# A change to a kernel

A Trainium2 kernel in raw Bass. Each change is traced through the code before it is run; then its result is given, and at the end why.

## The inputs

From the reference program:

~~~python
D_MODEL = 2048
BATCH = 1
SEQ = 512
DEPTH = 1
DEC_BATCH = 8
DEC_SEQ = 8
PAST_LEN = 2048
PAGE_SIZE = 128
ATT_WIDTH = D_MODEL // 2
SSM_WIDTH = D_MODEL - ATT_WIDTH
HEAD_DIM = 128
N_ATT_HEADS = ATT_WIDTH // HEAD_DIM
SSM_GROUP = 16
N_SSM_GROUPS = SSM_WIDTH // SSM_GROUP
SSM_STATE = 64
D_FF = 4 * D_MODEL
Q_BLOCK = 128
ALPHA = (2 * DEPTH) ** 0.25
BETA = (8 * DEPTH) ** -0.25
LN_EPS = 1e-5
N_MOD = 6
IN_COLS = 3 * ATT_WIDTH + N_ATT_HEADS + SSM_WIDTH
SCALE = HEAD_DIM ** -0.5
FORGET_BIAS_LO = 2.0
FORGET_BIAS_HI = 10.0
kernel_name = "fox_s5_parallel_heads_deepnorm_adaln_step"
~~~

The reference program's inputs, by name, type and shape:

~~~text
x_prompt: float32 [1, 512, 2048]
x_sample: float32 [8, 8, 2048]
c_prompt: float32 [1, 2048]
c_sample: float32 [8, 2048]
cache_k: float32 [1, 160, 128, 8, 128]
cache_v: float32 [1, 160, 128, 8, 128]
cache_logf: float32 [1, 160, 128, 8]
state_ssm_re: float32 [1, 8, 64, 64]
state_ssm_im: float32 [1, 8, 64, 64]
page_table: int32 [8, 16]
w_ada: float32 [1, 2048, 12288]
b_ada: float32 [1, 12288]
w_in: float32 [1, 2048, 4104]
b_f: float32 [1, 8]
w_o: float32 [1, 2048, 2048]
a_re: float32 [1, 64, 64]
a_im: float32 [1, 64, 64]
log_dt: float32 [1, 64]
b_re: float32 [1, 64, 64, 16]
b_im: float32 [1, 64, 64, 16]
c_re: float32 [1, 64, 16, 64]
c_im: float32 [1, 64, 16, 64]
d_skip: float32 [1, 64, 16]
w_glu: float32 [1, 64, 16, 32]
b_glu: float32 [1, 64, 32]
ln1_g: float32 [1, 2048]
ln1_b: float32 [1, 2048]
w_up: float32 [1, 2048, 8192]
w_down: float32 [1, 8192, 2048]
ln2_g: float32 [1, 2048]
ln2_b: float32 [1, 2048]
~~~

## The kernel

This version passes the check below. Parts that the changes do not touch are left out, as marked.

~~~python
import math
from contextlib import ExitStack
import concourse.bass as bass
from concourse import mybir
ALU = mybir.AluOpType
ACT = mybir.ActivationFunctionType
AX = mybir.AxisListType
F32 = mybir.dt.float32
F32R = mybir.dt.float32r
I32 = mybir.dt.int32
P = 128
D = 2048
KC = D // P
SEQ = 512
NB = 8
NQ = 8
NS = NB * NQ
NT = SEQ // P
# ... lines 19 to 26 left out
GC = 16
NST = 64
T = 8
NCH = SEQ // T
NJ = NCH + NB
GP = G // 2
# ... lines 33 to 48 left out
CW = 512
LAG = 3
class Own:
    def __init__(self, eng, sem):
        self.eng, self.sem, self.n = eng, sem, 0
    def __call__(self, ins):
        ins.then_inc(self.sem, 1)
        self.n += 1
        self.eng.wait_ge(self.sem, self.n)
# ... lines 58 to 61 left out
def program(nc, a, o):
    with ExitStack() as ctx:
# ... lines 64 to 71 left out
        REUSED = {"page0": ("ada_full0", 176), "page1": ("ada_full1", 176), "page2": ("ada_full2", 176),
# ... lines 73 to 78 left out
                  "d_const": ("hsel", 1), "totl": ("lf_e", 1), "offs": ("f_acc", 1), "D": ("lg", 1),
                  "D_out": ("v_out", 64), "exp": ("p_T", 32), "pt_t": ("p_t", 32), "pt_ev": ("kout", 8),
                  "o_n": ("kturn", 8), "o_T": ("tokT", 3), "o_ev": ("lfT", 1), "z2": ("lfo", 1),
                  "mix_hi": ("X_re", 16), "mix_lo": ("X_im", 16), "mix_lo_v": ("silu", 1), "x1": ("X_t", 16), "r_hi": ("X_T", 16),
                  "r_lo": ("s_acc", 16), "r_sq": ("S_ev", 16), "y_row": ("y_acc", 16), "y_out": ("gelu", 16),
                  "y_acc2": ("glu", 16), "qz0": ("gain", 1), "qz": ("powers", 1), "draw0": ("bb", 1),
# ... lines 85 to 91 stand in the diff
            return REUSED[name][1] if name in REUSED else 0
        def S(name):
            if name in REUSED:
                name = REUSED[name][0]
            if name not in sems:
                sems[name] = ctx.enter_context(nc.semaphore(name))
            return sems[name]
# ... lines 99 to 117 left out
        mv = const("mv", [P, 2])
# ... lines 119 to 124 left out
        soft = const("soft", [P, 8])
        pages = const("pages", [1, NB * PAGES], I32)
        pageid = const("pageid", [P, 1], I32)
        m8 = const("m8", [P, T])
# ... lines 129 to 147 left out
        u_d = scratch("u_d", (AW, T, NJ))
# ... lines 149 to 160 left out
        ust = at("ust", [P, 4, T, NCH], R0 + 53248)
# ... lines 162 to 197 left out
        def split_dve(e, g, gl):
            e.wait_ge(S("w_hi"), g + 1)
            nc.vector.tensor_tensor(wlo[gl % NW][:, :, :], rawt(g)[:, :, :],
                                    whi[gl % NW][:, :, :].bitcast(F32), ALU.subtract).then_inc(S("w_lo"), 1)
        def load_w(e, g, gl, src, first):
            if raw_before(g) is not None:
                e.wait_ge(S("w_lo"), raw_before(g) + 1)
            e.dma_start(rawt(g)[:, :, :], src.rearrange("(k p) n -> p k n", p=P)).then_inc(raw_count(g)[0], 16)
        def pe_chunk(e, c, g0, gl0, kinds, nk, hi, lo, sm, free, after=None, need=None, close=True, end=None,
                     tiles=range(TILES), where=bank):
            for gi in range(nk // GK if end is None else end):
                e.wait_ge(S("w_lo"), g0 + gi + 1)
                hw, lw = whi[(gl0 + gi) % NW], wlo[(gl0 + gi) % NW]
                for k2 in range(GK):
                    k = gi * GK + k2
                    for t in tiles:
# ... lines 214 to 219 left out
                        if t < NT and kinds == "w":
                            n = slice(t * P, t * P + P)
# ... lines 222 to 224 left out
                        elif t < NT:
                            n = slice(t * P, t * P + P)
# ... lines 227 to 238 left out
        def norm_dve(e, own, name, src, t, wait, rnd=0, dst=None, st=None):
# ... lines 240 to 244 left out
            if st is None:
                for i in range(4):
                    ins = nc.vector.bn_stats(stats[0:r, i, :], src[0:r, i * 512:i * 512 + 512])
                own(ins)
                st = stats[0:r, :, :]
            own(nc.vector.bn_aggr(mv[0:r, :], st.rearrange("p a b -> p (a b)")))
            nc.vector.tensor_scalar(rstd[0:r, 0:1], mv[0:r, 1:2], EPS, None, ALU.add).then_inc(S(name + "_var"), 1)
            e.wait_ge(S(name + "_std"), n)
            own(nc.vector.reciprocal(rstd[0:r, 1:2], rstd[0:r, 0:1]))
            dst = src[0:r, :] if dst is None else dst
            return nc.vector.tensor_scalar(dst, src[0:r, :], mv[0:r, 0:1], rstd[0:r, 1:2],
                                           ALU.subtract, ALU.mult)
# ... lines 257 to 262 left out
        def norm2_act(e, t, rnd):
            r = tile_rows(t)
            v = (rstd[0:r, 0:1], soft[0:r, 6:7])[rnd - 1]
# ... lines 266 to 270 left out
        def turn_pe(e, name, src, t, rnd=0, only=None):
            e.wait_ge(S(name + "_xn"), TILES * rnd + t + 1)
            for i, (tt, q) in enumerate(GROUPS):
# ... lines 274 to 278 left out
                if t < NT:
                    for b in range(4):
                        mm = nc.tensor.transpose(acc[:, b * P:b * P + P],
                                                 src[:, (4 * q + b) * P:(4 * q + b + 1) * P], ident[:, :])
                else:
                    for b in range(8):
                        mm = nc.tensor.transpose(acc[:, b * NS:b * NS + NS],
                                                 src[0:NS, (8 * q + b) * P:(8 * q + b + 1) * P], ident[0:NS, 0:NS])
                mm.then_inc(S(name + "_turn"), 1)
        def turn_keep(e, t):
            for i, (tt, q) in enumerate(GROUPS):
# ... lines 290 to 292 left out
                if t < NT:
                    dst, src = xv[:, 4 * q:4 * q + 4, t * P:t * P + P], ps[4 + 2 * (i % 2)][:, :].rearrange(
                        "p (k n) -> p k n", k=4)
                else:
                    dst, src = xsv[:, 8 * q:8 * q + 8, :], ps[4 + 2 * (i % 2)][:, :].rearrange("p (k n) -> p k n", k=8)
                nc.scalar.activation(dst, src, ACT.Copy).then_inc(S("a_val"), 1)
        def modulate(e, own, j):
# ... lines 300 to 306 left out
            ks = slice(4 * j, 4 * j + 4)
            shape = [P, 4, NB, NQ]
            v = xsv[:, ks, :].rearrange("p k (b q) -> p k b q", b=NB)
            sc = modT[:, KC + 4 * j:KC + 4 * j + 4, 1:1 + NB].unsqueeze(3).to_broadcast(shape)
            sh = modT[:, ks, 1:1 + NB].unsqueeze(3).to_broadcast(shape)
            own(nc.vector.tensor_tensor(v, v, sc, ALU.mult))
            nc.vector.tensor_tensor(v, v, sh, ALU.add).then_inc(S("m_val"), 1)
            for k in (4 * j + 1, 4 * j + 3):
                e.wait_ge(S("m_hi"), k + j + 1)
                nc.vector.tensor_tensor(xlo[:, k, :], xv[:, k, :], xhi[:, k, :].bitcast(F32),
                                        ALU.subtract).then_inc(S("m_low"), 1)
            e.wait_ge(S("m_hi"), 5 * j + 5)
            nc.vector.tensor_tensor(xsm[:, ks, NS:2 * NS], xsv[:, ks, :], xsm[:, ks, 0:NS].bitcast(F32),
                                    ALU.subtract).then_inc(S("m_low"), 1)
        def modulate_high(e, j):
# ... lines 322 to 325 left out
            ks = slice(4 * j, 4 * j + 4)
            nc.scalar.activation(xsm[:, ks, 0:NS], xsv[:, ks, :], ACT.Copy).then_inc(S("m_hi"), 1)
        def modulate_low(e, k):
            e.wait_ge(S("m_hi"), k + k // 4 + 1)
            nc.gpsimd.tensor_tensor(xlo[:, k, :], xv[:, k, :], xhi[:, k, :].bitcast(F32),
                                    ALU.subtract).then_inc(S("m_lo"), 1)
        def turn_rows(e, own, name, shift):
            for i, (t, q) in enumerate(GROUPS):
# ... lines 334 to 341 left out
                sh = modT[:, shift * KC + 8 * q:shift * KC + 8 * q + 8, 1:1 + NB]
                own(nc.vector.tensor_tensor(vv, ps[turn_bank(i)][:, :].rearrange("p (k b q) -> p k b q", k=8, b=NB),
                                            sc.unsqueeze(3).to_broadcast(shape), ALU.mult))
                nc.vector.tensor_tensor(vv, vv, sh.unsqueeze(3).to_broadcast(shape),
# ... lines 346 to 368 left out
        def turn_pool(e, name, i):
            e.wait_ge(S(name + "_hi"), i + 1)
            nc.gpsimd.tensor_tensor(turn_dst(i, 1), turn_src(i), turn_dst(i, 0).bitcast(F32),
                                    ALU.subtract).then_inc(S(name + "_lo"), 1)
# ... lines 373 to 403 left out
        def gate_dma(e, ev):
            kind, m = ev
# ... lines 406 to 432 left out
        def ada_event_pe(e, ev):
            kind, m = ev
            i = gate_index(m)
            if kind == "turn":
                e.wait_ge(S("ada_g"), m + 1)
                e.wait_ge(S("ada_m"), m)
                done = sum(1 for k in range(ADA1, m) if gate_index(k) is not None)
                if done:
                    e.wait_ge(S("gate_row"), done)
# ... lines 442 to 449 left out
        def ada_slot(e, x):
# ... lines 451 to 464 left out
            ev = ada_events(x)
# ... lines 466 to 480 left out
        def p_sp(e):
# ... lines 482 to 489 left out
            for i, src in enumerate([qs_d, o["k_sample"][0].rearrange("b q h d -> (b q) (h d)"), us_d]):
                e.dma_start(tok[:, i, :], src).then_inc(S("tok_in"), 16)
# ... lines 492 to 516 left out
        def p_pool(e):
# ... lines 518 to 522 left out
            for k in range(8):
                e.dma_start(u_d[k * P:k * P + P, :, NCH:NJ], usb[:, k, :, :]).then_inc(S("usb_out"), 16)
# ... lines 525 to 528 left out
            for t in range(NT):
                e.wait_ge(S("kout"), 2 * t + 2)
                e.dma_start(o["k_prompt"][0, 0, t * P:t * P + P].rearrange("s h d -> s (h d)"),
                            kout[t][:, :]).then_inc(S(f"k_out{t % 2}"), 16)
# ... lines 533 to 538 left out
            sh = [P, GP, GC]
# ... lines 540 to 549 left out
            e.wait_ge(S("cc"), 2)
            for i in range(2):
                done = ("Y_re", "Y_im")[i]
                for k in range(2):
                    gs = slice(GH * k, GH * k + GH)
                    sh = [P, GH, T, GC]
# ... lines 556 to 561 left out
                    nc.gpsimd.tensor_tensor(y, y, ytmp[:, :, :, :], (ALU.add, ALU.subtract)[i]).then_inc(S(done), 1)
                    e.wait_ge(S(done), k + 1)
        def p_pe(e):
# ... lines 565 to 601 left out
            def values(h):
                e.wait_ge(S("p_T"), 4 * h + 4)
                if h >= 1:
                    e.wait_ge(S("cc"), 2)
# ... lines 606 to 652 left out
        def p_dve(e):
# ... lines 654 to 665 left out
            nc.vector.tensor_tensor(nhl[lo, :], nraw[lo, :], nhl[lo, :].bitcast(F32), ALU.subtract).then_inc(
# ... lines 667 to 710 left out
        def p_act(e):
# ... lines 712 to 742 left out
            for h in range(H):
# ... lines 744 to 754 left out
                if h == 1:
                    for i in range(2):
# ... lines 757 to 759 left out
                        nc.scalar.activation(cc[:, i], cT, ACT.Copy, scale=(1.0, -1.0)[i]).then_inc(S("cc"), 1)
                if h == H - 1:
                    e.wait_ge(S("powers"), 1)
                    nc.scalar.activation(ps[3][:, :], PR[:, :, :, :].rearrange("p i g t -> p (i g t)"), ACT.Copy).then_inc(
                        S("prp"), 1)
# ... lines 765 to 767 left out
        zs_d = scratch("zs_d", (AW, T, NJ))
        GH = GP // 2
        NX = GP // 2
        Y = [at(f"Y{i}", [P, GP, T + 1, GC], W0 + 18432 * i) for i in range(2)]
        Sj = at("Sj", [P, NJ, 2, GP], W0 + 36864)
        ytmp = at("ytmp", [P, GH, T, GC], W0 + 36864)
# ... lines 774 to 778 left out
        Hd = at("Hd", [P, 2, GP, NJ], W0 + 92160)
        craw = at("craw", [P, 2, 4, P], W0 + 36864)
        Kst = at("Kst", [32, GP, T * GC], W0 + 92160)
# ... lines 782 to 784 left out
        Xn = [at(f"Xn{i}", [P, 2, 2, T, GC], W0 + (73728, 94208)[i]) for i in range(2)]
        XT = [at(f"XT{i}", [P, 4, P], W0 + 87552 + 2048 * i) for i in range(2)]
        xtmp = at("xtmp", [P, 2, T, GC], W0 + 121344)
        xtmp2 = at("xtmp2", [P, 2, T, GC], W0 + 119296)
        wbd = at("wbd", [P, 8, 2, P], W0 + 110592)
        zg = at("zg", [P, 8, T * NJ], W0 + 55296)
        Hst = at("Hst", [P, NCH + 1, 2, GP], R0 + 16384)
        bb = at("bb", [P, 2, GP, GC], W0 + 111104)
        bt = at("bt", [P, 2, GP, GC], W0 + 40960)
        cc = at("cc", [P, 2, GP, GC], W0 + 115200)
        Mb = [at(f"Mb{i}", [P, 8, P], R0 + 33280 + 4096 * i) for i in range(3)]
        P9 = at("P9", [P, T + 1, 2, GP], R0 + 49664)
        PR = at("PR", [P, 2, GP, T], R0 + 56064)
        hs = at("hs", [P, 2, NB, GP], R0 + 47616)
        prm = at("prm", [P, 16, GP], R0 + 51968)
        rt = at("rt", [P, 2, 2, GP], R0 + 54016)
# ... lines 801 to 809 left out
        L16 = at("L16", [P, 2, GP], R0 + 60416)
        L32 = at("L32", [P, 2, GP], R0 + 60672)
        h0r = at("h0r", [P, 2, 2, P], R0 + 16384)
        hout = at("hout", [P, 2, 3, P], W0 + 118784)
        zr = at("zr", [P, 8, T, NJ], R0 + 16384)
        XP = 8
        GLN = T * NJ // 2
# ... lines 817 to 822 left out
        GK0 = GW + NX - 2
# ... lines 824 to 878 left out
        def s_sp(e):
# ... lines 880 to 889 left out
            e.dma_start(kpad_d.rearrange("g c w -> (g c) w").rearrange("(p x) w -> p x w", p=P)[:, :, 0:112],
                        zt[:, :, :]).then_inc(S("k_out"), 16)
            for g in range(GW + 8, GR):
                adw_load(e, g)
            e.wait_ge(S("k_out"), 16)
            e.wait_ge(S("s_acc"), NX)
            e.wait_ge(S("X_im"), NX)
# ... lines 897 to 901 left out
            e.dma_start(kpad_d.rearrange("(gp r) c w -> (r c) gp w", r=2)[:, :, 112:240], Kst[:, :, :]).then_inc(
                S("k_out"), 16)
            e.wait_ge(S("ada_used"), NGC * ADA - 4)
            e.wait_ge(S("k_out"), 32)
            def z_store(q):
                e.wait_ge(S("gelu"), 4 * q + 4)
                for t in range(T):
# ... lines 909 to 915 left out
            for b in range(8):
# ... lines 917 to 920 left out
                for s in range(T):
                    w = (T - 1 - s) * GC
# ... lines 923 to 955 left out
        def s_pe(e):
# ... lines 957 to 967 left out
            def inputs(b):
# ... lines 969 to 971 left out
                if b >= 2:
                    e.wait_ge(S("S_ev"), b - 1)
# ... lines 974 to 982 left out
            for b in range(NX):
                if b + 1 < NX:
# ... lines 985 to 999 left out
            for b in range(8):
                if b >= 2:
                    e.wait_ge(S("K_ev"), b - 1)
                for q in range(4):
                    gp = 4 * b + q
                    acc = ps[6 + b % 2]
                    nc.tensor.matmul(acc[0:32, q * P:q * P + P], Kbd[:, 0, gp, :], Y[0][:, gp, 0:T, :], start=True,
# ... lines 1007 to 1009 left out
                    mm = nc.tensor.matmul(acc[0:32, q * P:q * P + P], Kbd[:, 1, gp, :], Y[1][:, gp, 0:T, :],
# ... lines 1011 to 1018 left out
            e.wait_ge(S("scan_end"), B("scan_end") + 1)
            for g in range(GR, GR + 4):
                adw_pe(e, g)
            e.wait_ge(S("ada_g"), ADA - 1)
            e.wait_ge(S("ada_m"), ADA - 1)
            def states():
                e.wait_ge(S("hs"), 1)
                for i in range(2):
                    for k in range(2):
                        nc.tensor.transpose(ps[0][:, (2 * i + k) * P:(2 * i + k + 1) * P],
# ... lines 1029 to 1035 stand in the diff
                if b >= 2:
                    e.wait_ge(S("gelu"), 2 * b - 2)
                for q in range(4):
                    gp = 4 * b + q
                    acc = [ps[2 + 2 * (b % 2) + r][:, q * NJ:q * NJ + NJ] for r in range(2)]
                    for r in range(2):
                        nc.tensor.matmul(acc[r], Mb[b % 3][:, 2 * q + r, :], U[:, 2 * gp + r, :], start=True,
                                         stop=False)
                    for i in range(2):
                        for r in range(2):
                            rp = slice(r * 64, r * 64 + 64)
                            mm = nc.tensor.matmul(acc[r], Y[i][rp, gp, 1:T + 1, :], Hd[rp, i, gp, :], start=False,
# ... lines 1048 to 1074 left out
                if b % 2 == 1 and b >= 3:
                    gates(b // 2 - 1)
            gates(3)
        def s_pool(e):
            own = owns["pool"]
            p_done(e)
            e.dma_start(pageid[:, :], a["page_table"].rearrange("b (k o) -> (b k) o", o=1)).then_inc(S("pageid"), 16)
# ... lines 1082 to 1089 stand in the diff
                                 a["cache_logf"][0].rearrange("n s h -> n (s h)"),
                                 bass.IndirectOffsetOnAxis(ap=pageid[:, 0:1], axis=0)).then_inc(S("lf_in"), 16)
            e.wait_ge(S("ada_used"), NGC * ADA)
            nc.gpsimd.memset(wbd[:, 4:8, :, :], 0.0).then_inc(S("wbd0"), 1)
            nc.gpsimd.memset(one[:, :], 1.0).then_inc(S("one"), 1)
            e.wait_ge(S("D"), B("D") + 1)
            e.dma_start(d_d[:, :, :], pre[:, :, :]).then_inc(S("D_out"), 16)
# ... lines 1097 to 1099 left out
        def x_part(e, own, b):
            gs = slice(2 * b, 2 * b + 2)
            sh = [P, 2, T, GC]
            side = b < XP
            tab = ps[3][:, :].rearrange("p (i g t) -> p i g t", i=2, g=GP) if side else PR
            pr, pi = (tab[:, k, gs, :].unsqueeze(3).to_broadcast(sh) for k in (0, 1))
            mid = [ps[2][:, i * 256:i * 256 + 256].rearrange("p (q t c) -> p q t c", q=2, t=T) if side else
                   (xtmp, xtmp2)[i][:, :, :, :] for i in (0, 1)]
            br, bi = (bb[:, k, gs, :].unsqueeze(2).to_broadcast(sh) for k in (0, 1))
# ... lines 1109 to 1117 left out
            nc.vector.tensor_tensor(xr_, xr_, mid[0], ALU.subtract).then_inc(S("X_re"), 1)
# ... lines 1119 to 1134 left out
        (LDT, ARE, AIM, ARD, ANG, MAG, RED, K0, SIN, COS, DEN, NR_, KRE, KIM, T1, T2) = (
            prm[:, i, :] for i in range(16))
        LR, LI = P9[:, 1, 0, :], P9[:, 1, 1, :]
        V = nc.vector
# ... lines 1139 to 1169 left out
        def prm_gain(e, own):
# ... lines 1171 to 1174 left out
            own(V.memset(P9[:, 0, 0, :], 1.0))
            own(V.memset(P9[:, 0, 1, :], 0.0))
# ... lines 1177 to 1185 left out
            own(V.tensor_tensor(KIM, KIM, T2, ALU.subtract))
            V.tensor_tensor(KIM, KIM, DEN, ALU.mult).then_inc(S("gain"), 1)
            e.wait_ge(S("gain"), 1)
        def prm_powers(e, own):
            for k in range(2, T + 1):
                sh = [P, 2, GP]
                V.tensor_tensor(rt[:, 0], P9[:, k - 1], LR.unsqueeze(1).to_broadcast(sh), ALU.mult)
                own(V.tensor_tensor(rt[:, 1], P9[:, k - 1], LI.unsqueeze(1).to_broadcast(sh), ALU.mult))
                V.tensor_tensor(P9[:, k, 0], rt[:, 0, 0], rt[:, 1, 1], ALU.subtract)
                own(V.tensor_tensor(P9[:, k, 1], rt[:, 0, 1], rt[:, 1, 0], ALU.add))
# ... lines 1196 to 1201 stand in the diff
            V.tensor_reduce(selj[:, :], ident[:, :].rearrange("p (j i) -> p i j", j=4), AX.X, ALU.add).then_inc(
                S("selj"), 1)
            e.wait_ge(S("bb"), 1)
            e.wait_ge(S("prp"), B("prp") + 1)
            x_part(e, own, 0)
            e.wait_ge(S("p_acc"), H - 1)
            x_part(e, own, 1)
            p_done(e)
            for b in range(2, NX):
# ... lines 1211 to 1216 left out
            e.wait_ge(S("Y_im"), 2)
            e.wait_ge(S("eye16"), 1)
            e.wait_ge(S("Kbd"), 1)
            dsh = [32, GP, 32]
            V.tensor_tensor(dd[:, :, :], ident[0:32, 0:32].unsqueeze(1).to_broadcast(dsh),
                            d32[:, :].unsqueeze(2).to_broadcast(dsh), ALU.mult).then_inc(S("s_prm"), 1)
# ... lines 1223 to 1299 stand in the diff
            own(V.tensor_tensor(hs[:, 0], hs[:, 0], Sj[:, NCH:NJ, 0, :], ALU.add))
            own(V.tensor_tensor(hs[:, 1], hs[:, 1], Sj[:, NCH:NJ, 1, :], ALU.add))
            hw = prm[:, 0:8, :]
            own(V.tensor_tensor(hw, h0[:, 1], l8i, ALU.mult))
            own(V.tensor_tensor(hs[:, 0], hs[:, 0], hw, ALU.subtract))
            own(V.tensor_tensor(hw, h0[:, 0], l8i, ALU.mult))
            V.tensor_tensor(hs[:, 1], hs[:, 1], hw, ALU.add).then_inc(S("hs"), 1)
            e.wait_ge(S("h_T"), 1)
            e.wait_ge(S("X_im"), NX)
# ... lines 1309 to 1319 left out
            V.tensor_tensor(pre[:, :, :], offs[:, :].unsqueeze(2).to_broadcast([P, H, PAGE]), pre[:, :, :],
                            ALU.subtract).then_inc(S("D"), 1)
# ... lines 1322 to 1329 left out
        def s_act(e):
            p_done(e)
            def state_inputs(b):
# ... lines 1333 to 1336 left out
                nc.scalar.activation(Sj[:, :, :, 2 * b:2 * b + 2].rearrange("p j i q -> p q i j"),
                                     ps[b % 2][:, 0:4 * NJ].rearrange("p (q i j) -> p q i j", q=2, i=2),
                                     ACT.Copy).then_inc(S("S_ev"), 1)
            for b in range(NX):
# ... lines 1341 to 1351 left out
            state_inputs(NX - 1)
            for b in range(8):
                e.wait_ge(S("K_acc"), b + 1)
                nc.scalar.activation(Kst[:, 4 * b:4 * b + 4, :], ps[6 + b % 2][0:32, :].rearrange(
                    "p (q w) -> p q w", q=4), ACT.Copy).then_inc(S("K_ev"), 1)
                if b in K_PART:
                    adw_part(e, K_PART[b])
                if b in K_MOD:
# ... lines 1360 to 1365 stand in the diff
            for i in range(2):
                nc.scalar.activation(Hd[:, i, :, 0:NCH].rearrange("p g (a b) -> p g a b", b=2)[:, :, :, 0],
                                     Hst[:, 0:NCH, i, :].rearrange("p (a b) g -> p g a b", b=2)[:, :, :, 0],
                                     ACT.Copy).then_inc(S("Hd"), 1)
            adw_part(e, ADA - 1)
            def sigmoids(q):
# ... lines 1372 to 1390 left out
        RING = 12
# ... lines 1392 to 1429 left out
        def cache_pages(e, ns):
            loads = page_list()
            e.wait_ge(S("pages_in"), 16)
            for n in ns:
# ... lines 1434 to 1437 left out
                if k < PAGES:
                    c = b * PAGES + k
                    r = e.value_load(pages[0:1, c:c + 1], min_val=0, max_val=NPOOL - 1)
                    dst, src = pg[n % RING][:, :], a[cache][0][bass.ds(r, 1)].rearrange("o p h d -> (o p) (h d)")
                else:
                    dst, src = pg[n % RING][0:NQ, :], o["v_sample"][0, b].rearrange("q h d -> q (h d)")
                e.dma_start(dst, src).then_inc(S(f"page{n % RING}"), 16)
# ... lines 1445 to 1448 left out
        def d_pool(e):
# ... lines 1450 to 1453 left out
            for r in (0, 32):
                own(nc.gpsimd.tensor_copy(
                    sel[r:r + H, :].rearrange("h (j x) -> h j x", j=4)[:, :, 0:2 * NQ].rearrange(
                        "h j (a q) -> h j a q", a=2),
                    ident[r:r + H, r:r + H].rearrange("h (a j) -> h j a", a=2).unsqueeze(3).to_broadcast(
# ... lines 1459 to 1474 left out
        def bias(e, b):
# ... lines 1476 to 1488 left out
            lo = slice(32, 32 + H)
            nc.gpsimd.tensor_tensor(dhl[lo, :], draw[lo, :], dhl[lo, :].bitcast(F32), ALU.subtract).then_inc(
                S("d_lo"), 1)
        def d_pe(e):
# ... lines 1493 to 1509 left out
            def score(i):
# ... lines 1511 to 1517 left out
                cols = slice(i % KG * 512, i % KG * 512 + 512)
# ... lines 1519 to 1525 left out
                if i % KG == KG - 1:
# ... lines 1527 to 1529 left out
                    cols = slice(b * NQ, b * NQ + NQ)
# ... lines 1531 to 1590 left out
        def kt_evac(e, i, odd):
            if i >= 2:
                e.wait_ge(S("s_done"), B("s_done") + i - 1)
            for h in range(odd, H, 2):
                e.wait_ge(S("kturn_d"), B("kturn_d") + H * i + h + 1)
                if odd:
# ... lines 1597 to 1619 left out
        def d_dve(e):
# ... lines 1621 to 1624 left out
            for half in range(2):
                hs4 = slice(4 * half, 4 * half + 4)
# ... lines 1627 to 1712 left out
        feps = at("feps", [P, 1], FIN0 + 160)
# ... lines 1714 to 1773 left out
        def f_sp(e):
# ... lines 1775 to 1783 left out
            for i, t in enumerate(FT):
                dst = (o["y_prompt"][0, t * P:t * P + P] if t < NT else o["y_sample"].rearrange("b q d -> (b q) d"))
                for half in range(2):
                    cs = slice(half * (D // 2), (half + 1) * (D // 2))
                    e.wait_ge(S("y_row"), B("y_row") + 2 * i + half + 1)
                    e.dma_start(dst[:, cs], yt[0:tile_rows(t), t, cs]).then_inc(S("out"), 16)
            e.wait_ge(S("out"), 32 * TILES)
        def stream(e, split, chunks, evac, after=None):
# ... lines 1792 to 1808 left out
        def last_low(e, x):
            e.wait_ge(S("w_hi"), FG + FS.index(x) + 1)
            nc.vector.tensor_tensor(FLO[x][:, :, :], raw[(FG + x) % NR][:, :, :], FHI[x][:, :, :].bitcast(F32),
                                    ALU.subtract).then_inc(S("w_lo"), 1)
# ... lines 1813 to 1816 left out
        def f_pool(e):
# ... lines 1818 to 1824 left out
            def rows_in(x):
# ... lines 1826 to 1829 left out
                for t in (TA, TB)[x // 4]:
                    src = x_p[t * P:t * P + P, cs] if t < NT else x_s[:, cs]
                    e.dma_start(xr[n % 2][t][0:tile_rows(t), :], src).then_inc(S(f"row_in{n % 2}"), 16)
# ... lines 1833 to 1844 left out
            e.dma_start(brow[1][:, :], a["ln1_b"][:, D // 2:].to_broadcast([P, D // 2])).then_inc(S("gb_in"), 16)
            e.dma_start(grow[:, :], a["ln1_g"].to_broadcast([P, D])).then_inc(S("gb_in"), 16)
            e.dma_start(brow[0][:, :], a["ln1_b"][:, 0:D // 2].to_broadcast([P, D // 2])).then_inc(S("gb_in"), 16)
# ... lines 1848 to 1869 left out
            def last_rows():
# ... lines 1871 to 1873 left out
                e.dma_start(g2row[0][:, :], gate_prompt(1, slice(0, D))).then_inc(S("g2_in"), 16)
                e.dma_start(g2row[1][0:NS, :], gate_sample(1, slice(0, D))).then_inc(S("g2_in"), 16)
                e.dma_start(grow2[:, :], a["ln2_g"].to_broadcast([P, D])).then_inc(S("last_in"), 16)
                e.dma_start(brow2[:, :], a["ln2_b"].to_broadcast([P, D])).then_inc(S("last_in"), 16)
            for f in range(NF):
# ... lines 1879 to 1882 left out
                for i, t in enumerate(RT):
                    e.wait_ge(S("r_hi"), B("r_hi") + 4 * f + i + 1)
                    nc.gpsimd.tensor_tensor(rlo[f % 2][:, t, :], rv[f % 2][:, t, :],
                                            rhi[f % 2][:, t, :].bitcast(F32), ALU.subtract).then_inc(S("r_lo"), 1)
        def mix_part(i, lo):
            if i < 4:
                ks = slice(4 * i, 4 * i + 4)
                dst = (xhi, xlo)[lo][:, ks, :]
# ... lines 1891 to 1894 left out
            dst = xsm[:, 8 * i - 32:8 * i - 24, lo * NS:lo * NS + NS]
# ... lines 1896 to 1898 left out
        def mix_high(e, parts):
            for i in parts:
                dst, src = mix_part(i, 0)
                nc.scalar.activation(dst, src, ACT.Copy).then_inc(S("mix_hi"), 1)
        def mix_low(e, eng, parts, done):
            for i in parts:
                e.wait_ge(S("mix_hi"), B("mix_hi") + i + 1)
                dst, src = mix_part(i, 1)
                eng.tensor_tensor(dst, src, mix_part(i, 0)[0].bitcast(F32), ALU.subtract).then_inc(S(done), 1)
# ... lines 1908 to 1910 left out
        def f_act(e):
# ... lines 1912 to 1927 left out
            def xn_act(t):
                r = tile_rows(t)
                e.wait_ge(S("a_nb"), t + 1)
                nc.scalar.activation(xn2[0:r, :], yt[0:r, t, :], ACT.Identity, scale=soft[0:r, 6:7],
                                     bias=soft[0:r, 7:8]).then_inc(S("a_xn"), 1)
# ... lines 1933 to 2010 left out
            def deviation(i):
                r = tile_rows(FT[i])
                e.wait_ge(S("fin_m"), B("fin_m") + i + 1)
                if i == 0:
                    e.wait_ge(S("feps"), B("feps") + 1)
# ... lines 2016 to 2018 left out
                nc.scalar.activation(fstd[0:r, i % 2:i % 2 + 1], fsq[0:r, i % 2:i % 2 + 1], ACT.Sqrt, scale=1.0 / D,
                                     bias=feps[0:r, :]).then_inc(S("fin_std"), 1)
# ... lines 2021 to 2146 left out
        def f_dve(e):
# ... lines 2148 to 2161 left out
            def ln1(t):
# ... lines 2163 to 2169 left out
                V.tensor_scalar(rstd[0:r, 0:1], mv[0:r, 1:2], EPS, None, ALU.add).then_inc(S("a_var"), 1)
# ... lines 2171 to 2181 left out
            def ln3(t):
# ... lines 2183 to 2190 left out
                V.tensor_scalar(soft[0:r, 6:7], soft[0:r, 5:6], EPS, None, ALU.add).then_inc(S("a_var"), 1)
# ... lines 2192 to 2243 left out
            def evac_f(ch):
# ... lines 2245 to 2264 left out
                for t in (3, 4, 0, 1, 2):
                    y = yt[0:tile_rows(t), t, cs]
                    src = ps[bank(t, c)][0:tile_rows(t), :]
# ... lines 2268 to 2271 left out
                    if f == NF - 2:
                        e.wait_ge(S("gated"), 4)
                        e.wait_ge(S("g2_in"), B("g2_in") + 32)
                        if t < 4:
                            v = x1g[t % 2][:, :]
                            V.tensor_tensor(v, src, g2row[0][:, cs], ALU.mult).then_inc(S(f"out{t}"), 1)
                            e.wait_ge(S(f"out{t}"), c + 1)
                            own(V.tensor_tensor(y, y, v, ALU.add))
                        else:
                            V.tensor_tensor(csm[:, :], csm[:, :], src, ALU.add).then_inc(S("csum"), 1)
# ... lines 2282 to 2295 left out
                V.tensor_copy(soft[:, 2:3], mv[:, 0:1]).then_inc(S("y_acc2"), 1)
            def split_f(g):
                if g in TURN_AT:
                    f = TURN_AT[g]
                    e.wait_ge(S("rs_hi"), f + 1)
                    V.tensor_tensor(rsm[f % 2][:, :, NS:], ps[bank(0, up_chunk(f))][:, 0:4 * NS].rearrange(
                        "p (k n) -> p k n", k=4), rsm[f % 2][:, :, 0:NS].bitcast(F32), ALU.subtract).then_inc(
# ... lines 2303 to 2314 left out
            V.memset(feps[:, :], EPS).then_inc(S("feps"), 1)
# ... lines 2316 to 2322 left out
            def last_sum(i, n):
# ... lines 2324 to 2327 left out
                src = ps[fin_bank(t, n)][0:r, :]
                if i == 0 and n == 0:
                    e.wait_ge(S("y_acc2"), B("y_acc2") + 4 * (NF - 1) - 1)
                if t == NT:
                    v = (csm, csu)[n % 2][:, :]
                    e.wait_ge(S("csf"), n + 1)
                    V.tensor_tensor(v, v, src, ALU.add).then_inc(S("fin_out"), 1)
# ... lines 2335 to 2338 left out
                    V.tensor_copy(soft[:, 2:3], mv[:, 0:1]).then_inc(S("fin_y"), 1)
# ... lines 2340 to 2344 left out
                V.tensor_tensor(v, src, g2row[0][:, cs], ALU.mult).then_inc(S("fin_out"), 1)
                e.wait_ge(S("fin_out"), 4 * i + n + 1)
                V.tensor_tensor(y, y, v, ALU.add).then_inc(S("fin_y"), 1)
            def centre(i):
# ... lines 2349 to 2357 left out
                V.scalar_tensor_tensor(znorm[i % 2][0:r, :], yt[0:r, t, :], fmean[0:r, i % 2:i % 2 + 1],
                                       grow2[0:r, :], ALU.add, ALU.mult).then_inc(S("fin_z"), 1)
            def finish(i):
# ... lines 2361 to 2363 left out
                e.wait_ge(S("fin_z"), B("fin_z") + i + 1)
# ... lines 2365 to 2414 left out
        def _(e):
            own = owns["pool"] = Own(e, S("pool_own"))
            def load_x(t):
# ... lines 2418 to 2421 left out
                src = x_p[t * P:t * P + P, :] if t < NT else x_s
                e.dma_start(xrow[t % 3][0:tile_rows(t), :], src).then_inc(S(f"x_in{t % 3}"), 16)
# ... lines 2424 to 2454 left out
            nc.gpsimd.tensor_tensor(wfl[:, :, 0:H], wfr[:, :, :], wfh[:, :, 0:H].bitcast(F32),
                                    ALU.subtract).then_inc(S("wf"), 1)
# ... lines 2457 to 2460 left out
            for c, (kind, col, half) in enumerate(PJ):
                hs = slice(half * CW, half * CW + CW)
                e.wait_ge(S("csum"), c + 1)
                dst = {"q": qs_d, "u": us_d, "k": o["k_sample"][0].rearrange("b q h d -> (b q) (h d)"),
                       "v": o["v_sample"][0].rearrange("b q h d -> (b q) (h d)")}[kind]
                e.dma_start(dst[:, hs], csum[c % 2][:, :]).then_inc(S(f"csum_out{c % 2}"), 16)
                if kind == "u":
                    for t in range(NT):
                        e.wait_ge(S(f"out{t}"), c + 1)
                        r0 = half * CW + t * P
                        e.dma_start(u_d[r0:r0 + P, :, 0:NCH], ust[:, t, :, :]).then_inc(S("ust_out"), 16)
# ... lines 2472 to 2484 left out
        def evac(c, t, eng, kind, half):
            src = ps[bank(t, c)]
            if kind in "qk":
                dst = (qT if kind == "q" else kT)[:, half * 4 + t, :]
            elif kind == "u":
                dst = ust[:, t, :, :]
                src = src[:, :].rearrange("p (j s) -> p s j", s=T)
            else:
                dst = vtok[:, t, half * CW:half * CW + CW]
            if kind != "u":
                src = src[:, :]
# ... lines 2496 to 2580 left out
        def _(e):
# ... lines 2582 to 2597 left out
            def ready(k):
                e.wait_ge(S("m_lo"), k // 2 + 1)
                e.wait_ge(S("m_low"), 3 * (k // 4) + 3)
# ... lines 2601 to 2628 left out
            done = 0
# ... lines 2630 to 2654 left out
            e.wait_ge(S("wf"), 1)
# ... lines 2656 to 2780 left out
    arrays, ins, outs = {}, {}, {}
# ... lines 2782 to 2784 left out
        ins[name] = nc.dram_tensor(f"in_{name}", x.shape, mybir.dt.from_np(x.dtype), kind="ExternalInput").ap()
# ... lines 2786 to 2790 left out
~~~

## The check

Each version is built for the chip and then run in the instruction-level simulator with its race detector on. The run must end, and the outputs must be finite and agree with the reference within bounds. A version can fail by a data race, a semaphore race, a deadlock, NaN or inf, wrong values, a read of memory that it has not written, or a refusal by the build. The simulator fills memory that was never written with NaN and refuses most reads of bytes that still belong to an earlier tile.

## Change 1, to the kernel above

~~~diff
--- before.py
+++ after.py
@@ -85,7 +85,7 @@
                   "raw_full3": ("k_out", 32), "raw_full4": ("zg_in", 64), "raw_full5": ("adb_full2", 816),
                   "p_sum": ("scT", 1), "selj": ("lf_l", 1), "x1_in": ("wf_in", 16), "g2_in": ("gb_in", 48), "fin_q": ("sig", 16),
                   "fin_std": ("s_prm", 1), "fin_m": ("K_ev", 8), "fin_s": ("K_acc", 8), "fin_y": ("m_val", 20),
-                  "fin_z": ("h_T", 1), "feps": ("wf", 1), "prp": ("cc", 2), "hst": ("cc", 3), "scan_end": ("cc", 4)}
+                  "fin_z": ("h_T", 1), "feps": ("wf", 1), "prp": ("cc", 2), "scan_in": ("m_low", 12), "hst_p": ("m_lo", 8), "hst": ("cc", 3), "scan_end": ("cc", 4)}
         sems = {}
         owns = {}
         def B(name):
@@ -1029,7 +1029,7 @@
                                             hs[:, i, 4 * k:4 * k + 4, :].rearrange("p b g -> p (b g)"), ident[:, :])
                     mm = nc.tensor.transpose(ps[1][0:GP, i * P:i * P + P], Hst[:, NCH, i, :], ident[:, :])
                 mm.then_inc(S("h_T"), 1)
-            e.wait_ge(S("Hd"), 4)
+            e.wait_ge(S("Hd"), 6)
             e.wait_ge(S("S_ev"), NX)
             def outputs(b):
                 e.wait_ge(S(f"M_in{b % 3}"), 128 * (b // 3) + 128)
@@ -1082,8 +1082,15 @@
             e.dma_start(pages[:, :], a["page_table"].rearrange("(o b) k -> o (b k)", o=1)).then_inc(S("pages_in"), 16)
             nc.gpsimd.memset(zt[:, :, :], 0.0).then_inc(S("zt"), 1)
             nc.gpsimd.memset(Kbd[:, :, :, :], 0.0).then_inc(S("Kbd0"), 1)
+            e.wait_ge(S("scan_in"), B("scan_in") + 1)
+            e.wait_ge(S("S_ev"), NX)
+            scan_states(own, nc.gpsimd, GQ, rq, "hst_p")
+            e.wait_ge(S("hst_p"), B("hst_p") + 1)
+            odd = scan_odd(own, nc.gpsimd, GQ, "hst_p")
             e.wait_ge(S("K_acc"), 8)
+            e.wait_ge(S("k_out"), 32)
             e.wait_ge(S("s_acc"), NX)
+            odd_out(nc.gpsimd, GQ, odd)
             nc.gpsimd.memset(wbd[:, 0:4, :, :], 0.0).then_inc(S("wbd0"), 1)
             e.wait_ge(S("pageid"), 16)
             e.indirect_dma_start(lfr[:, :, :].rearrange("p s h -> p (s h)"), None,
@@ -1196,6 +1203,61 @@
             for s in range(T):
                 ins = V.tensor_copy(PR[:, :, :, s], P9[:, T - 1 - s])
             ins.then_inc(S("powers"), 1)
+        GV, GQ = slice(0, 22), slice(22, GP)
+        rq = prm[:, 8:12, :].rearrange("p (a i) g -> p a i g", a=2)
+        def times(own, eng, dst, src, lr, li, tmp):
+            for i in (0, 1):
+                ins = eng.tensor_tensor(tmp[:, :, i], src[:, :, i], lr, ALU.mult)
+            own(ins)
+            own(eng.tensor_tensor(dst, dst, tmp, ALU.add))
+            for i in (0, 1):
+                ins = eng.tensor_tensor(tmp[:, :, i], src[:, :, 1 - i], li, ALU.mult)
+            own(ins)
+            eng.tensor_tensor(dst[:, :, 0], dst[:, :, 0], tmp[:, :, 0], ALU.subtract)
+            own(eng.tensor_tensor(dst[:, :, 1], dst[:, :, 1], tmp[:, :, 1], ALU.add))
+        def pairs(gs):
+            return (Sj[:, 0:NCH, :, gs].rearrange("p (a b) i g -> p a b i g", b=2)[:, :, b] for b in (0, 1))
+        def power(tab, n, gs):
+            return (tab[:, i, gs].unsqueeze(1).to_broadcast([P, n, gs.stop - gs.start]) for i in (0, 1))
+        def scan_states(own, eng, gs, r, done):
+            HC, HQ = NCH // 2, NCH // 4
+            ev, od = pairs(gs)
+            f8r, f8i = power(P9[:, T], HC, gs)
+            times(own, eng, od, ev, f8r, f8i, Hst[:, 33:33 + HC, :, gs])
+            o1, o3 = (Sj[:, 0:NCH, :, gs].rearrange("p (a b) i g -> p a b i g", b=4)[:, :, b] for b in (1, 3))
+            w16r, w16i = power(L16, HQ, gs)
+            times(own, eng, o3, o1, w16r, w16i, Hst[:, 33:33 + HQ, :, gs])
+            l32r, l32i = power(L32, 2, gs)
+            r = r[:, :, :, gs]
+            for j in range(0, NCH, 4):
+                eng.tensor_tensor(r[:, 0], Hst[:, j, :, gs], l32r, ALU.mult)
+                own(eng.tensor_tensor(r[:, 1], Hst[:, j, :, gs], l32i, ALU.mult))
+                own(eng.tensor_tensor(r[:, 0], r[:, 0], Sj[:, j + 3, :, gs], ALU.add))
+                eng.tensor_tensor(Hst[:, j + 4, 0, gs], r[:, 0, 0], r[:, 1, 1], ALU.subtract)
+                own(eng.tensor_tensor(Hst[:, j + 4, 1, gs], r[:, 0, 1], r[:, 1, 0], ALU.add))
+            h4, h2 = (Hst[:, 0:NCH, :, gs].rearrange("p (a b) i g -> p a b i g", b=4)[:, :, b] for b in (0, 2))
+            eng.tensor_tensor(h2[:, :, 0], h4[:, :, 0], w16r, ALU.mult)
+            eng.tensor_tensor(o3[:, :, 0], h4[:, :, 1], w16i, ALU.mult)
+            eng.tensor_tensor(h2[:, :, 1], h4[:, :, 1], w16r, ALU.mult)
+            own(eng.tensor_tensor(o3[:, :, 1], h4[:, :, 0], w16i, ALU.mult))
+            own(eng.tensor_tensor(h2, h2, o1, ALU.add))
+            own(eng.tensor_tensor(h2[:, :, 1], h2[:, :, 1], o3[:, :, 1], ALU.add))
+            eng.tensor_tensor(h2[:, :, 0], h2[:, :, 0], o3[:, :, 0], ALU.subtract).then_inc(S(done), 1)
+        def scan_odd(own, eng, gs, done):
+            ev, od = pairs(gs)
+            f8r, f8i = power(P9[:, T], NCH // 2, gs)
+            he, ho = (Hst[:, 0:NCH, :, gs].rearrange("p (a b) i g -> p a b i g", b=2)[:, :, b] for b in (0, 1))
+            eng.tensor_tensor(ho[:, :, 0], he[:, :, 0], f8r, ALU.mult)
+            eng.tensor_tensor(od[:, :, 0], he[:, :, 1], f8i, ALU.mult)
+            eng.tensor_tensor(ho[:, :, 1], he[:, :, 1], f8r, ALU.mult).then_inc(S(done), 1)
+            own(eng.tensor_tensor(od[:, :, 1], he[:, :, 0], f8i, ALU.mult))
+            own(eng.tensor_tensor(ho, ho, ev, ALU.add))
+            return ho, od
+        def odd_out(eng, gs, odd):
+            ho, od = odd
+            hodd = Hd[:, :, gs, 0:NCH].rearrange("p i g (a b) -> p i b a g", b=2)
+            eng.tensor_tensor(hodd[:, 1, 1], ho[:, :, 1], od[:, :, 1], ALU.add).then_inc(S("Hd"), 1)
+            eng.tensor_tensor(hodd[:, 0, 1], ho[:, :, 0], od[:, :, 0], ALU.subtract).then_inc(S("Hd"), 1)
         def s_dve(e):
             own = owns["dve"]
             V = nc.vector
@@ -1223,77 +1285,26 @@
             e.wait_ge(S("prm_T"), 2)
             nc.vector.tensor_copy(h0[:, :, :, :].rearrange("p i b g -> p (i b g)"), ps[2][:, :]).then_inc(
                 S("prm_ev"), 1)
+            own(V.memset(Hst[:, 0, :, :], 0.0))
+            sh = [P, 2, GP]
+            for dst, src in ((L16, P9[:, T]), (L32, L16)):
+                sr, si = (src[:, i, :].unsqueeze(1).to_broadcast(sh) for i in (0, 1))
+                V.tensor_tensor(rt[:, 0], src[:, :, :], sr, ALU.mult)
+                own(V.tensor_tensor(rt[:, 1], src[:, :, :], si, ALU.mult))
+                V.tensor_tensor(dst[:, 0], rt[:, 0, 0], rt[:, 1, 1], ALU.subtract)
+                own(V.tensor_tensor(dst[:, 1], rt[:, 0, 1], rt[:, 1, 0], ALU.add))
+            V.tensor_copy(soft[:, 0:1], mv[:, 0:1]).then_inc(S("scan_in"), 1)
+            e.wait_ge(S("scan_in"), B("scan_in") + 1)
             e.wait_ge(S("prm_ev"), 2)
             e.wait_ge(S("S_ev"), NX)
-            own(V.memset(Hst[:, 0, :, :], 0.0))
-            sh = [P, 2, GP]
-            l8r, l8i = (P9[:, T, i, :].unsqueeze(1).to_broadcast(sh) for i in (0, 1))
-            V.tensor_tensor(rt[:, 0], P9[:, T], l8r, ALU.mult)
-            own(V.tensor_tensor(rt[:, 1], P9[:, T], l8i, ALU.mult))
-            V.tensor_tensor(L16[:, 0], rt[:, 0, 0], rt[:, 1, 1], ALU.subtract)
-            own(V.tensor_tensor(L16[:, 1], rt[:, 0, 1], rt[:, 1, 0], ALU.add))
-            HC = NCH // 2
-            ev, od = (Sj[:, 0:NCH].rearrange("p (a b) i g -> p a b i g", b=2)[:, :, b] for b in (0, 1))
-            full = [P, HC, GP]
-            f8r, f8i = (P9[:, T, i, :].unsqueeze(1).to_broadcast(full) for i in (0, 1))
-            tmp = Hst[:, 33:33 + HC]
-            for i in (0, 1):
-                ins = V.tensor_tensor(tmp[:, :, i], ev[:, :, i], f8r, ALU.mult)
-            own(ins)
-            own(V.tensor_tensor(od, od, tmp, ALU.add))
-            for i in (0, 1):
-                ins = V.tensor_tensor(tmp[:, :, i], ev[:, :, 1 - i], f8i, ALU.mult)
-            own(ins)
-            V.tensor_tensor(od[:, :, 0], od[:, :, 0], tmp[:, :, 0], ALU.subtract)
-            own(V.tensor_tensor(od[:, :, 1], od[:, :, 1], tmp[:, :, 1], ALU.add))
-            l16r, l16i = (L16[:, i].unsqueeze(1).to_broadcast(sh) for i in (0, 1))
-            V.tensor_tensor(rt[:, 0], L16[:, :], l16r, ALU.mult)
-            own(V.tensor_tensor(rt[:, 1], L16[:, :], l16i, ALU.mult))
-            V.tensor_tensor(L32[:, 0], rt[:, 0, 0], rt[:, 1, 1], ALU.subtract)
-            own(V.tensor_tensor(L32[:, 1], rt[:, 0, 1], rt[:, 1, 0], ALU.add))
-            HQ = NCH // 4
-            o1, o3 = (Sj[:, 0:NCH].rearrange("p (a b) i g -> p a b i g", b=4)[:, :, b] for b in (1, 3))
-            wide = [P, HQ, GP]
-            w16r, w16i = (L16[:, i].unsqueeze(1).to_broadcast(wide) for i in (0, 1))
-            tmp = Hst[:, 33:33 + HQ]
-            for i in (0, 1):
-                ins = V.tensor_tensor(tmp[:, :, i], o1[:, :, i], w16r, ALU.mult)
-            own(ins)
-            own(V.tensor_tensor(o3, o3, tmp, ALU.add))
-            for i in (0, 1):
-                ins = V.tensor_tensor(tmp[:, :, i], o1[:, :, 1 - i], w16i, ALU.mult)
-            own(ins)
-            V.tensor_tensor(o3[:, :, 0], o3[:, :, 0], tmp[:, :, 0], ALU.subtract)
-            own(V.tensor_tensor(o3[:, :, 1], o3[:, :, 1], tmp[:, :, 1], ALU.add))
-            l32r, l32i = (L32[:, i].unsqueeze(1).to_broadcast(sh) for i in (0, 1))
-            for j in range(0, NCH, 4):
-                V.tensor_tensor(rt[:, 0], Hst[:, j], l32r, ALU.mult)
-                own(V.tensor_tensor(rt[:, 1], Hst[:, j], l32i, ALU.mult))
-                own(V.tensor_tensor(rt[:, 0], rt[:, 0], Sj[:, j + 3], ALU.add))
-                V.tensor_tensor(Hst[:, j + 4, 0], rt[:, 0, 0], rt[:, 1, 1], ALU.subtract)
-                own(V.tensor_tensor(Hst[:, j + 4, 1], rt[:, 0, 1], rt[:, 1, 0], ALU.add))
-            h4, h2 = (Hst[:, 0:NCH].rearrange("p (a b) i g -> p a b i g", b=4)[:, :, b] for b in (0, 2))
-            V.tensor_tensor(h2[:, :, 0], h4[:, :, 0], w16r, ALU.mult)
-            V.tensor_tensor(o3[:, :, 0], h4[:, :, 1], w16i, ALU.mult)
-            V.tensor_tensor(h2[:, :, 1], h4[:, :, 1], w16r, ALU.mult)
-            own(V.tensor_tensor(o3[:, :, 1], h4[:, :, 0], w16i, ALU.mult))
-            own(V.tensor_tensor(h2, h2, o1, ALU.add))
-            own(V.tensor_tensor(h2[:, :, 1], h2[:, :, 1], o3[:, :, 1], ALU.add))
-            V.tensor_tensor(h2[:, :, 0], h2[:, :, 0], o3[:, :, 0], ALU.subtract).then_inc(S("hst"), 1)
+            scan_states(own, V, GV, rt, "hst")
             e.wait_ge(S("hst"), B("hst") + 1)
-            he, ho = (Hst[:, 0:NCH].rearrange("p (a b) i g -> p a b i g", b=2)[:, :, b] for b in (0, 1))
-            V.tensor_tensor(ho[:, :, 0], he[:, :, 0], f8r, ALU.mult)
-            V.tensor_tensor(od[:, :, 0], he[:, :, 1], f8i, ALU.mult)
-            V.tensor_tensor(ho[:, :, 1], he[:, :, 1], f8r, ALU.mult).then_inc(S("scan_end"), 1)
-            own(V.tensor_tensor(od[:, :, 1], he[:, :, 0], f8i, ALU.mult))
-            own(V.tensor_tensor(ho, ho, ev, ALU.add))
+            odd = scan_odd(own, V, GV, "scan_end")
             e.wait_ge(S("K_acc"), 8)
             e.wait_ge(S("k_out"), 32)
             e.wait_ge(S("s_acc"), NX)
             V.tensor_copy(Hd[:, :, :, NCH:NJ], h0[:, :, :, :].rearrange("p i b g -> p i g b"))
-            hodd = Hd[:, :, :, 0:NCH].rearrange("p i g (a b) -> p i b a g", b=2)
-            V.tensor_tensor(hodd[:, 1, 1], ho[:, :, 1], od[:, :, 1], ALU.add).then_inc(S("Hd"), 1)
-            V.tensor_tensor(hodd[:, 0, 1], ho[:, :, 0], od[:, :, 0], ALU.subtract).then_inc(S("Hd"), 1)
+            odd_out(V, GV, odd)
             l8r, l8i = (P9[:, T, i, :].unsqueeze(1).to_broadcast([P, NB, GP]) for i in (0, 1))
             for i in range(2):
                 own(V.tensor_tensor(hs[:, i], h0[:, i], l8r, ALU.mult))
@@ -1360,6 +1371,7 @@
                     adw_mod(e, K_MOD[b])
             adw_mod(e, ADA - 2)
             e.wait_ge(S("hst"), B("hst") + 1)
+            e.wait_ge(S("hst_p"), 1)
             e.wait_ge(S("K_acc"), 8)
             e.wait_ge(S("k_out"), 32)
             e.wait_ge(S("s_acc"), NX)
~~~

### Trace

1. The hunks in order.
 - REUSED gains `"scan_in": ("m_low", 12)` and `"hst_p": ("m_lo", 8)`.
 - s_pe raises its wait on `Hd` from 4 to 6.
 - s_pool gains the recurrence for columns GQ = 22..31, a wait on `k_out` 32, and `odd_out`. It touches Sj, Hst, rq (prm rows 8..11) and Hd.
 - Helper functions are added: `times`, `pairs`, `power`, `scan_states`, `scan_odd`, `odd_out`.
 - s_dve makes Hst[:, 0], L16 and L32 before its `S_ev` wait, signals `scan_in`, and scans only columns 0..21.
 - s_act gains `e.wait_ge(S("hst_p"), 1)` before its copies of Hst into Hd.

2. Are the two aliases counted correctly? `modulate` increments `m_low` at k = 4j+1, at k = 4j+3 and once for the sample part. That is 3 per j, and four j give 12. The `ready` function waits for `m_lo` at `k // 2 + 1`, which is 8 at k = 15. `modulate_low` issues those on gpsimd. The old totals are therefore 12 and 8, matching the table. `scan_in` is raised by Vector and `m_low` was too; `hst_p` is raised by Pool and `m_lo` was too. The bases hold.

3. `S(name)` maps `hst_p` to the physical semaphore `m_lo` and adds no offset. The offset comes only from `B(name)`, which returns 8. After the modulate phase the physical value is 8. The last instruction of `scan_states` on Pool brings it to 9, and the third instruction of `scan_odd` brings it to 10. Pool's own wait is `B("hst_p") + 1` = 9, which is correct.

4. Is the new helper legal on Pool? Its operands are Sj, Hst, P9, L16, L32, prm and Hd, all created with `at(...)` at W0 or R0 addresses, so they are SBUF. The Trainium skill's PSUM page forbids Pool only PSUM operands. All accesses keep the full partition dimension, so each Q7 core reads only its own partitions.

5. Scratch for the helper: `Hst[:, 33:33 + HC, :, gs]` covers rows 33..64 of 65, in the engine's own columns. Pool's `r` is rq, prm rows 8..11, reshaped to [P, 2, 2, 10]. Vector's later `hw = prm[:, 0:8, :]` stops at row 7, and Vector's parameter work using rows 8..11 precedes `scan_in`. Vector keeps rt for its own loop. The halves do not touch each other.

6. The serial loop on Pool runs as follows. At j = 0 it reads Hst[:, 0], set by Vector's memset before `scan_in`, and Sj row 3, and writes Hst row 4. At j = 32 it reads row 32 and Sj row 35, and writes row 36. Row 36 was scratch earlier, but the `own` calls in `times` closed those reads. At j = 60 it reads row 60 and Sj row 63, and writes row 64 = NCH. Then h2 fills rows 2, 6, ..., 62. Rows 4, 8, ... and 2, 6, ..., with row 0 from Vector's memset, together give all even rows for columns 22..31.

7. Is the earlier memset of Hst[:, 0] safe? Hst starts at R0 + 16384, as does h0r. Vector has passed `e.wait_ge(S("prm_T"), 2)` and issued the h0 copy from ps[2] before the memset. If those transposes are the readers of h0r, that wait closes it; the transposes themselves are left out. L16 at R0 + 60416 and L32 at R0 + 60672 lie above PR, which ends at 56064 + 2048 = 58112. Some of their other neighbours are in left-out lines.

8. Does Pool start too early? It waits for `scan_in` at 13, and the signalling copy comes after the `own` of the last L32 write. It also waits for `S_ev` at NX = 16, so Activation has filled Sj. Both inputs are ordered.

9. Could the added Pool waits form a cycle? Pool waits for scan_in (Vector), S_ev (Activation), K_acc, k_out 32 and s_acc. Its zt and Kbd memsets, which others need, are issued before the scan. The printed SP lines leading to k_out 32 wait for k_out 16, s_acc and X_im, with some lines left out. The later `wbd0` and `lf_in` are only delayed. No cycle appears in the printed lines.

10. Output side: `odd_out` on Pool writes Hd[:, :, 22:32, odd] after K_acc 8 and k_out 32, so the Kst bytes underneath, at the same W0 + 92160, have been stored. Increments of `Hd` are now Activation 2, Vector 2 and Pool 2, a total of 6, which is what s_pe waits for. The count agrees.

11. What orders Activation's copy? Its source is `Hst[:, 0:NCH, i, :].rearrange(...)[:, :, :, 0]`, all 32 columns of the even rows 0, 2, ..., 62. Vector writes columns 0..21, ordered by `e.wait_ge(S("hst"), B("hst") + 1)`, since its last h2 write carries that increment. Pool writes columns 22..31. The only wait naming them is `e.wait_ge(S("hst_p"), 1)`. By step 3 the semaphore is already 8 from the modulate phase, long before the scan, so this wait passes at once. The level carrying the signal would be 9.

12. Can another wait on Activation cover it indirectly? `hst` comes from Vector, which after `scan_in` waits for prm_ev, S_ev and its own semaphores; none comes from Pool's scan. `K_acc` comes from s_pe, whose K loop has no printed dependency on the scan. `k_out` 32 comes from SP's store of Kst, and its printed waits do not touch Pool's recurrence. `s_acc` NX is raised earlier still. `adw_mod` bodies are left out, but they serve the modulation and their callers are unchanged. So nothing printed orders Pool's writes to Hst rows 2..62, columns 22..31, before Activation's reads.

13. Would timing hide it? Pool runs 16 serial trips of five small operations, plus wide ones, beside Vector doing the same. The Trainium skill's GPSIMD page gives about half Vector's rate on two-input elementwise operations, though Pool has 10 columns against 22. Either may finish first. Even if Pool finishes first, no semaphore edge exists and the detector judges the edge. If Activation reads first, stale bytes reach Hd.

14. The remaining reader is `states()`, which transposes Hst[:, NCH, i, :] after `hs`, a Vector signal that says nothing of Pool's row 64. The `Hd` wait of 6 precedes the outputs loop in s_pe and would order a call made after it, since Pool's `odd_out` follows its scan. The call site is left out, so this stays open and is secondary. The scan_end wait before `adw_pe` now speaks only for Vector; the printed lines do not settle whether it guards any bytes.

15. Weighing: aliases, operands, counts and the split of columns hold. The missing base in Activation's `hst_p` wait leaves a write by Pool and a read by Activation of the same Hst bytes unordered on every schedule. It is not primarily a semaphore race, because the wait is met by old, settled increments; the harm lies in the data. Wrong values or NaN could follow, but the unordered access is met first. The forecast is a data race.

Verdict before the run: it fails with a data race (chance of passing: 4 in 100).

### Result

The version failed with a data race.

~~~text
RaceCondition: Single-core race (core 0)
READ(Hst_152) without proper synchronization with prior op WRITE(Hst_152) which is Pool instruction #99, but this READ is only synchronized with Pool instructions through #95.
Prior Instruction I-5737 :  PL TensorTensor wait:S[pool_own]>=26 out=[dt.float32@Hst_152_set+2134:[[4160, 128], [64, 32], [1, 10]]] in=[dt.float32@Sj_131_set+54:[[4608, 128], [128, 32], [1, 10]], dt.float32@P9_159_set+566:[[576, 128], [0, 32], [1, 10]]] op=AluOpType.mult 
Current Instruction I-7040 : ACT Activation wait:S[s_acc]>=16 out=[dt.float32@Hd_138_set:[[4608, 128], [72, 32], [2, 32]]] in=[dt.float32@Hst_152_set:[[4160, 128], [1, 32], [128, 32]], 0, 1, 0] func=ActivationFunctionType.Copy  update:S[Hd]++1
~~~

## Trying a fix

Step 11 found this fault: Activation's wait on `hst_p` lacks its base. The read I-7040 takes even rows, all 32 columns. Pool's write I-5737 (#99) starts at 2134 = 33 * 64 + 22, its scratch in columns 22..31, while Activation is synchronized with Pool only through #95.

~~~diff
--- before.py
+++ after.py
@@ -1372,5 +1372,5 @@
             adw_mod(e, ADA - 2)
             e.wait_ge(S("hst"), B("hst") + 1)
-            e.wait_ge(S("hst_p"), 1)
+            e.wait_ge(S("hst_p"), B("hst_p") + 1)
             e.wait_ge(S("K_acc"), 8)
             e.wait_ge(S("k_out"), 32)
~~~

The wait now needs 9, raised by Pool's last h2 write after the `own` waits on all earlier writes of even rows, so it covers scratch and states alike. Pool's scan does not need Activation's later `Hd` copies, so no cycle appears. The count of 10 follows Pool's own wait for 9. Left-out aliases of `Hd` or `m_lo`, and the call site of `states()`, could still hide a second fault. A pass is the likelier end. Chance of passing: 82 in 100.

The patched version passed the check.

The run confirms that waiting for 9 orders Activation's copy after Pool's `scan_states`, and that the left-out aliases and the call site of `states()` hid no second fault that the check sees; the patched version was not run on a chip. The patch cures the fault and gives up only the unsafe early read: the split of the columns stays. The printed code shows no other wait on `hst_p` without its base.

## Why change 1 failed

The deciding rule is in the code: `S(name)` adds no offset, so each wait under a reused name with a nonzero base has to add `B(name)` itself. Before the change Vector scanned all the columns, and Activation's wait on `hst`, which has its base, covered them. The Trainium skill's architecture page says that engines run in parallel and synchronise only through semaphores, so a chip can also copy scratch or stale states into `Hd`.

The trace in hindsight. The forecast was right. Step 11 decided it, with the level taken from step 3 and the indirect paths tried in step 12; these hold.

Step 12 rested on the left-out `adw_mod` bodies and partly on left-out SP lines; the message settles it, because the read is synchronised with Pool only through #95 while the write is #99. Step 13 left the timing open, and so does the message: it names a scratch write that the read is not ordered after, not how far Pool had come. Step 7 leaned on left-out h0r lines.

Step 14 left row 64 and `scan_end` open. Those lines are the same in the patched version, so the check found no fault there; the left-out call site of `states()` still hides why.

To carry over. When a semaphore is reused under a second name with a nonzero base, check every wait on the new name, on each engine, for that base: a bare small count is already met by the earlier use and orders nothing.
